# A change to a kernel

A Trainium2 kernel in raw Bass. Each change is traced through the code before it is run; then its result is given, and at the end why.

## The inputs

From the reference program:

~~~python
D_MODEL = 1024
BATCH = 1
SEQ = 1024
DEPTH = 1
DEC_BATCH = 8
DEC_SEQ = 4
PAST_LEN = 2048
PAGE_SIZE = 128
CONV_CH = 512
CONV_W = 31
N_HEADS = 8
HEAD_DIM = 64
N_KV = 2
Q_PER_KV = N_HEADS // N_KV
ROPE_DIM = HEAD_DIM // 4
ROPE_THETA = 500000.0
CMP_BLOCK = 64
SEL_BLOCK = CMP_BLOCK
N_SEL = 16
WINDOW = 512
WIN_BLOCK = 128
CMP_HID = 2 * HEAD_DIM
D_MIX = CONV_CH + N_HEADS * HEAD_DIM
COL_Q = N_HEADS * HEAD_DIM
COL_KV = 2 * N_KV * HEAD_DIM
COL_GATE = 3 * N_HEADS
D_IN = 2 * CONV_CH + COL_Q + 3 * COL_KV + COL_GATE
N_GROUPS = 4
EXPERTS_PER_GROUP = 8
N_EXPERTS = N_GROUPS * EXPERTS_PER_GROUP
TOP_K = 2
D_EXPERT = 512
MOE_CHUNK = 128
RMS_EPS = 1e-6
LN_EPS = 1e-5
NEG_INF = -1e30
ATT_SCALE = HEAD_DIM ** -0.5
kernel_name = 'hymba_conformer_nsa_hmoe_step'
~~~

The reference program's inputs, by name, type and shape:

~~~text
x_prompt: float32 [1, 1024, 1024]
x_sample: float32 [8, 4, 1024]
cache_cmp_kv: float32 [1, 160, 128, 2, 2, 64]
cache_sel_kv: float32 [1, 160, 128, 2, 2, 64]
state_win_kv: float32 [1, 8, 512, 2, 2, 64]
state_conv: float32 [1, 8, 30, 512]
page_table: int32 [8, 16]
ln1: float32 [1, 1024]
w_in: float32 [1, 1024, 2328]
conv_dw_w: float32 [1, 31, 512]
conv_dw_b: float32 [1, 512]
conv_ln_g: float32 [1, 512]
conv_ln_b: float32 [1, 512]
cmp_pos_emb: float32 [1, 64, 2, 64]
w_cmp_k1: float32 [1, 64, 64, 128]
w_cmp_k2: float32 [1, 128, 64]
w_cmp_v1: float32 [1, 64, 64, 128]
w_cmp_v2: float32 [1, 128, 64]
out_norm_conv: float32 [1, 512]
out_norm_att: float32 [1, 512]
w_out: float32 [1, 1024, 1024]
ln2: float32 [1, 1024]
w_router_group: float32 [1, 1024, 4]
w_router_expert: float32 [1, 1024, 32]
w_exp_gate: float32 [1, 32, 1024, 512]
w_exp_up: float32 [1, 32, 1024, 512]
w_exp_down: float32 [1, 32, 512, 1024]
ln_final: float32 [1024]
~~~

## The kernel

This version passes the check below. Parts that the changes do not touch are left out, as marked.

~~~python
from contextlib import ExitStack
import concourse.bass as bass
import numpy as np
from concourse import mybir
ALU = mybir.AluOpType
ACT = mybir.ActivationFunctionType
AX = mybir.AxisListType
F32 = mybir.dt.float32
I32 = mybir.dt.int32
U32 = mybir.dt.uint32
P = 128
D = 1024
SEQ = 1024
NB, NS = 8, 4
# ... lines 15 to 20 left out
KT_ = D // P
TILES = 9
NQ = 8
TOKENS = SEQ + NB * NS
# ... lines 25 to 30 left out
PAGES = PAST // PAGE
HALF = 4 * PAGES
EXPERTS, GROUPS, DE = 32, 4, 512
ROUNDS = EXPERTS
COLS = 2 * ROUNDS
# ... lines 36 to 92 left out
        self.eng, self.sem, self.count = eng, sem, count
# ... lines 94 to 97 left out
def build(nc, a):
    _, const_at, const_small = const_table()
    with ExitStack() as ctx:
        arena = ctx.enter_context(nc.sbuf_tensor("arena", [P, 52884], F32))
        ints = ctx.enter_context(nc.sbuf_tensor("ints", [P, 4 * ROUNDS + 5], I32))
        page_row = ctx.enter_context(nc.sbuf_tensor("page_row", [1, NB * PAGES], I32))[:]
        row_ints = page_row
        ps = ctx.enter_context(nc.psum_tensor("ps", [P, 8, 512], F32))
        scratch_h = nc.dram_tensor("scratch_h", [TOKENS, D], F32, kind="Internal").ap()
# ... lines 107 to 109 left out
        def sem(name):
            if name not in semaphores:
                semaphores[name] = nc.alloc_semaphore(name)
            return semaphores[name]
# ... lines 114 to 122 left out
        def flat(off, n):
            return arena[:, off:off + n]
# ... lines 125 to 129 left out
        A3 = take(4656)
# ... lines 131 to 133 left out
        def con(name, n=P):
            o, w = const_at[name]
            return CON[:n, o:o + w]
        ident = con("ident")
# ... lines 138 to 195 left out
        def load_pages(eng, cache, places, into, event, part=slice(0, 256)):
# ... lines 197 to 200 left out
        with nc.Block() as block:
            @block.sync
            def _(sp):
# ... lines 204 to 209 left out
                for t in range(TILES):
                    sp.dma_start(x_all[:rows(t), t, :], x_rows[t]).then_inc(sem(f"x_in{t}"), 16)
                    if t == 1:
                        sp.dma_start(CON, a["consts"][:, 0:const_small]).then_inc(sem("const_in"), 16)
                        sp.dma_start(gain[:, 0:D], a["ln1"].partition_broadcast(P)).then_inc(sem("ln1_in"), 16)
# ... lines 215 to 239 left out
            def _(pe):
# ... lines 241 to 315 left out
                for c in range(4):
                    pe.transpose(ps[:TAPS - 1, 0, c * P:(c + 1) * P], a_p[:, c, SEQ:SEQ + TAPS - 1], ident)
                for c in range(4):
                    mm = pe.transpose(ps[:NB * NS, 1, c * P:(c + 1) * P], a_s[:, c, TAPS - 1:, :], ident)
                mm.then_inc(sem("state_turned"), 1)
            @block.scalar
            def _(act):
                chain = Chain(act, sem("act_chain"), count["act"])
                def moments(t):
                    n = rows(t)
                    act.wait_ge(sem(f"x_in{t}"), 16)
                    chain(act.activation(p_sb[:n, 1, 0:D], x_all[:n, t, :], ACT.Square, scale=1 / 32,
# ... lines 328 to 330 left out
                    act.activation(sd[:n, t:t + 1], ms[:n, t:t + 1], ACT.Sqrt,
                                   bias=con("eps")[:n, 0:1]).then_inc(sem("sd_ready"), 1)
# ... lines 333 to 419 left out
            def _(dve):
                chain = Chain(dve, sem("dve_chain"), count["dve"])
                def normed(t):
# ... lines 423 to 427 left out
                    dve.scalar_tensor_tensor(xn[:n, t % 2, :], x_all[:n, t, :], rstd[:n, t:t + 1],
                                             gain[:n, 0:D], ALU.mult, ALU.mult).then_inc(sem("xn_ready"), 1)
# ... lines 430 to 472 left out
                def sample_taps(c):
                    o = acc_sample[c]
                    past = a_s[:, c].rearrange("p n b -> p (n b)")
                    windows = bass.AP(past.tensor, past.offset, [past.ap[0], [NB, TAPS], [1, NB * NS]])
                    chain(dve.tensor_tensor(tap_product, windows,
                                            dw[:, c, 0:TAPS].unsqueeze(2).to_broadcast([P, TAPS, NB * NS]), ALU.mult))
                    dve.sem_inc(sem("sample_tapped"), 1)
# ... lines 480 to 483 left out
                for t in range(TILES):
                    n = rows(t)
                    dve.wait_ge(sem("tm_copied"), t + 1)
                    cs = con("rope")[:n, 16 * t:16 * t + 16]
# ... lines 488 to 562 left out
        w_cmp1 = flat(A3, 8192).rearrange("p (v l h) -> p v l h", v=2, l=CMP // 2)
# ... lines 564 to 566 left out
        def cmp_pages(eng, q, odd):
            if q < 2:
                places = first_places[q, odd]
            else:
                places = page_places(eng, a["cache_cmp"], (2 * q + odd) * PAGES)
# ... lines 572 to 576 left out
            load_pages(eng, a["cache_cmp"], places, lambda k: pages[:, PAGES * b + k, :], f"cmp_page{b}")
        def cmp_bank(q, v):
            return 4 if (q, v) == (3, 1) else 4 + q
        with nc.Block() as block:
# ... lines 581 to 596 left out
            def _(pe):
                for t in range(TILES):
# ... lines 599 to 601 left out
                    for c in range(4):
                        filtered = acc_prompt[c][:, t * P:t * P + n] if t < NQ else acc_sample[c]
                        mm = pe.transpose(ps[:n, t % 4, c * P:(c + 1) * P], filtered, ident)
# ... lines 605 to 619 left out
                def blocks(q):
# ... lines 621 to 623 left out
                    for bank, to, o, m in ((0, 64 * q, 128 * q, 64), (1, 0, 512, PBLK))[:2 if q == 1 else 1]:
                        for g in range(KV):
                            pe.matmul(ps[:, bank, to:to + m], w_cmp2[:, 128 * g:128 * g + 128],
# ... lines 627 to 648 left out
            def _(act):
# ... lines 650 to 655 left out
                act.activation(csd, mv[:, :, 1], ACT.Sqrt, bias=con("eps")[:, 1:2]).then_inc(sem("conv_sd"), 1)
# ... lines 657 to 667 left out
                act.activation(csd, css, ACT.Sqrt, bias=con("eps")[:, 0:1]).then_inc(sem("conv_sd"), 1)
# ... lines 669 to 683 left out
                chain = Chain(dve, sem("dve_chain"), count["dve"])
# ... lines 685 to 740 left out
        pT = flat(A3, 3072).rearrange("p (s n) -> p s n", s=3)
        block_v = flat(A3 + 2048, 512)
        cmp_s = flat(A2b, 384).rearrange("p (s n) -> p s n", s=3)
        cmp_pT = flat(A3 + 3328, 256).rearrange("p (s n) -> p s n", s=2)
        weighted = flat(A3 + 3584, 512)
        cmp_add = flat(A3 + 4096, NQ * PBLK)
        neg_max = flat(A3 + 4224, 4)
        sums = flat(A3 + 4232, 32).rearrange("p (s w h) -> p s w h", s=2, w=2)
        small4 = flat(A3 + 4264, 64).rearrange("p (s n) -> p s n", n=16)
# ... lines 750 to 793 left out
        with nc.Block() as block:
# ... lines 795 to 800 left out
            def _(pe):
# ... lines 802 to 808 left out
                def turn_blocks(i):
# ... lines 810 to 812 left out
                    pe.transpose(ps[:, 2, 0:P], cmp_s[:, i % 3, :], ident).then_inc(sem("cmp_p_turned"), 1)
# ... lines 814 to 825 left out
                for g in range(KV):
                    mm = pe.matmul(ps[:, 5, 256 * g:256 * g + 256], con("rep_block", PBLK),
# ... lines 828 to 861 left out
                def turn(h):
                    m = keys(h // 2)
                    pe.wait_ge(sem("exp_done"), h + 1)
                    for c in range(first_chunk[h], first_chunk[h + 1]):
                        _, o, n = chunk_list[c]
                        bank_free("chunk", c)
                        for j in range(n):
                            mm = pe.transpose(ps[:, turn_bank("chunk", c), j * P:(j + 1) * P],
                                              probs_of(h, m)[:, (o + j) * P:(o + j + 1) * P], ident)
                        mm.then_inc(sem("turned"), 1)
                def values(p):
                    i, w, r = pairs[p]
                    first, m = span(i, w)
                    last = first_chunk[2 * p + 2] - 1
                    pe.wait_ge(sem("pT_act"), copied_by("act", last))
                    pe.wait_ge(sem("pT_dve"), copied_by("dve", last))
                    if r == 0 and p > 0:
                        pe.wait_ge(sem("out_copied"), p // R)
                    for j in range(m):
                        for g in range(KV):
                            mm = pe.matmul(ps[64 * g:64 * g + 64, 6, r * P:(r + 1) * P],
                                           vals[:, first + j, w, 64 * g:64 * g + 64],
                                           pT[:, (2 * p + g) % 3, j * P:(j + 1) * P],
                                           start=(j == 0), stop=(j == m - 1), tile_position=(0, 64 * g))
                    mm.then_inc(sem("valued"), 1)
                def turn_back(tile, w):
# ... lines 888 to 890 left out
                    for r in range(R):
                        mm = pe.transpose(ps[:, turn_bank("back", b), r * P:(r + 1) * P], outT[:, r * P:(r + 1) * P], ident)
# ... lines 893 to 919 left out
            def _(pool):
                for b in range(2):
                    places = page_places(pool, a["cache_sel"], HALF + b * PAGES)
                    if b == 1:
                        pool.wait_ge(sem("block_v_ready"), 1)
                    load_pages(pool, a["cache_sel"], places, lambda q: early_keys(b, q), f"sel_keys{b}", slice(0, P))
# ... lines 926 to 973 left out
            def _(dve):
                chain = Chain(dve, sem("dve_chain"), count["dve"])
                chain(dve.tensor_scalar(cmp_add, con("cmp_ok"), -NEG, NEG, ALU.mult, ALU.add))
# ... lines 977 to 981 left out
                for i in range(NQ + 1):
# ... lines 983 to 996 left out
                    if i >= 1:
# ... lines 998 to 1004 left out
                        if P * k < CMP - 1:
                            ok = con("cmp_ok")[:, PBLK * k:PBLK * k + PBLK].unsqueeze(1).to_broadcast([P, 8, PBLK])
# ... lines 1007 to 1010 left out
                def maximum(p):
# ... lines 1012 to 1014 left out
                    for g in range(KV):
                        h = 2 * p + g
                        s = scores(p, g)
                        if w == WIN and i >= 4:
                            dve.tensor_tensor(s[:, 0:P], s[:, 0:P], con("low"), ALU.add)
                        chain(dve.tensor_tensor(s[:, (m - 1) * P:m * P], s[:, (m - 1) * P:m * P], con("causal"),
# ... lines 1021 to 1052 left out
        s_sel = [flat(A3 + 2080 * half, PAST + 32) for half in range(2)]
        spare_values = flat(A2b, 2048)
        earlier, above, equal = (flat(A2b + 2048 + 512 * q, 512).rearrange("p (i j) -> p i j", i=16) for q in range(3))
        s_win = [flat(AQ + 4096 + 23 * P + 256, 544), flat(A2b + 2560, 544)]
        r5 = [A3 + 4160]
# ... lines 1058 to 1068 left out
        att_g = gain[:, D:D + 512]
# ... lines 1070 to 1073 left out
        OUT_BANK = (4, 5)
# ... lines 1075 to 1086 left out
        with nc.Block() as block:
            @block.sync
            def _(sp):
# ... lines 1090 to 1095 left out
                places = page_places(sp, a["cache_sel"], HALF + 2 * PAGES)
                sp.wait_ge(sem("s_scored"), 4)
                load_pages(sp, a["cache_sel"], places, lambda q: pages[:, 2 * PAGES + q, 0:P], "sel_keys2", slice(0, P))
                places = page_places(sp, a["cache_sel"], HALF)
# ... lines 1100 to 1102 left out
                load_pages(sp, a["cache_sel"], places, lambda q: pages[:, q, 0:P], "sel_values0", slice(P, 2 * P))
                places = page_places(sp, a["cache_sel"], HALF + 3 * PAGES)
# ... lines 1105 to 1107 left out
                load_pages(sp, a["cache_sel"], places, lambda q: pages[:, 3 * PAGES + q, P:2 * P], "sel_values3",
                           slice(P, 2 * P))
            @block.gpsimd
            def _(pool):
                places = page_places(pool, a["cache_sel"], HALF + 3 * PAGES)
                pool.wait_ge(sem("s_scored"), 4)
                load_pages(pool, a["cache_sel"], places, lambda q: pages[:, 3 * PAGES + q, 0:P], "sel_keys3", slice(0, P))
                places = page_places(pool, a["cache_sel"], HALF + 2 * PAGES)
                load_pages(pool, a["cache_sel"], places, lambda q: spare_values[:, P * q:P * q + P], "sel_values2",
                           slice(P, 2 * P))
                places = page_places(pool, a["cache_sel"], HALF + PAGES)
                load_pages(pool, a["cache_sel"], places, lambda q: pages[:, PAGES + q, 0:P], "sel_values1",
                           slice(P, 2 * P))
            @block.tensor
            def _(pe):
                def by_batch(half, bank, at, n, right, last=True):
                    for b in range(4):
                        mm = pe.matmul(ps[32 * b:32 * b + 32, bank, at:at + n], q_diag[:, 4 * half + b, :], right(b),
                                       start=True, stop=True, tile_position=(0, 32 * b))
                    return mm
                def small_scores():
# ... lines 1129 to 1133 left out
                    for half in range(2):
                        mm = pe.matmul(ps[:, ROW_BANK, 24 * half:24 * half + 24],
                                       con("pick_token", NB * NS)[:, P * half:P * half + P],
# ... lines 1137 to 1151 left out
                def importance():
                    pe.wait_ge(sem("s_cmp_normed"), 1)
                    for part in range(2):
                        for half in range(2):
                            o = 64 * part + 32 * half
                            mm = pe.matmul(ps[o:o + 32, RANK_BANK, 0:SBLK], con("of_query"), s_cmp[:, half, :],
                                           start=True, stop=True, tile_position=(0, o))
                    mm.then_inc(sem("importance"), 1)
                def spread_flags():
                    pe.wait_ge(sem("ranked"), 1)
                    pe.matmul(ps[:, RANK_BANK, 64:128], con("to_query"), flags, start=True, stop=True)\
                      .then_inc(sem("flags_spread"), 1)
                def turn(half, n):
                    if n < 4:
                        pe.wait_ge(sem("s_exp"), 3 * half + n // 2 + 1)
                        for j in range(4):
                            mm = pe.transpose(ps[:, turned_to[n], j * P:(j + 1) * P],
                                              s_sel[half][:, (4 * n + j) * P:(4 * n + j + 1) * P], ident)
                    elif n == 4:
                        pe.wait_ge(sem("s_exp"), 3 * half + 3)
                        for j in range(4):
                            mm = pe.transpose(ps[:, turned_to[n], j * P:(j + 1) * P], s_win[half][:, j * P:(j + 1) * P],
                                              ident)
                    else:
                        if half:
                            pe.wait_ge(sem("sample_out_copied"), 1)
                        pe.transpose(ps[:32, turned_to[n], 0:P], s_sel[half][:, PAST:PAST + 32], ident)
                        pe.transpose(ps[:32, turned_to[n], P:2 * P], s_win[half][:, 512:544], ident)
                        mm = pe.transpose(ps[:32, turned_to[n], 2 * P:3 * P], s_cmp[:, half, :], ident)
# ... lines 1181 to 1184 left out
                def values(half, at, terms):
                    for k, (left, right) in enumerate(terms):
                        for b in range(4):
                            o = slice(32 * b, 32 * b + 32)
                            mm = pe.matmul(ps[o, OUT_BANK[half], at:at + P], left[:, o], right(b), start=(k == 0),
                                           stop=(k == len(terms) - 1), tile_position=(0, 32 * b))
# ... lines 1191 to 1205 left out
                def turn_rows(half):
                    pe.wait_ge(sem("combined_rows"), half + 1)
                    pe.transpose(ps[:, ROW_BANK, 0:P], sample_rows, ident).then_inc(sem("sampled_turned"), 1)
# ... lines 1209 to 1229 left out
                for r in range(R):
                    mm = pe.transpose(ps[:32, ROW_BANK, r * P:(r + 1) * P], att_sT[:, r, :], ident)
                mm.then_inc(sem("sample_turned"), 1)
            def copy_turned_half(eng, copy, name, half):
                for n in range(6):
                    if turned_copier[n] == name:
                        eng.wait_ge(sem("s_turned"), 6 * half + n + 1)
                        bank = ps[:, turned_to[n], :].rearrange("p (s n) -> p s n", n=P)
                        if n == 5:
                            ins = copy(spT[:32, OWN_SEL:OWN_SEL + 3, :], bank[:32, 0:3])
                        else:
                            ins = copy(spT[:, 4 * n:4 * n + 4, :], bank)
                        ins.then_inc(sem(f"sT_{name}"), 1)
            @block.scalar
            def _(act):
# ... lines 1245 to 1254 left out
                act.activation(att_sd[:, 0:NQ], att_ss[:, 0:NQ], ACT.Sqrt, bias=con("eps")[:, 0:1])\
                   .then_inc(sem("att_sd"), 1)
                act.activation(forced, con("eps")[:, 0:1], ACT.Exp)
# ... lines 1258 to 1271 left out
            def _(dve):
                chain = Chain(dve, sem("dve_chain"), count["dve"])
# ... lines 1274 to 1279 left out
                own_head = con("own_head").unsqueeze(1).to_broadcast([P, 3, 8])
# ... lines 1281 to 1290 left out
                for part in range(2):
                    o = slice(64 * part, 64 * part + 64)
                    dve.tensor_copy(itself[o], ps[o, RANK_BANK, 16 * part:16 * part + 16])
# ... lines 1294 to 1297 left out
                chain(dve.tensor_tensor(equal, other, this, ALU.is_equal))
# ... lines 1299 to 1302 left out
                for part in range(2):
                    for half in range(2):
                        o = slice(64 * part + 32 * half, 64 * part + 32 * half + 32)
                        ins = dve.tensor_scalar(flags[o, 32 * half + 16 * part:32 * half + 16 * part + 16], rank[o],
# ... lines 1307 to 1312 left out
                def mask_scores(half):
                    own = con("own")[:, 32 * half:32 * half + 32]
# ... lines 1315 to 1327 left out
                    chain(dve.tensor_tensor(s_win[half][:, 0:512], ps[:, WIN_BANK, :], con("win"), ALU.add))
# ... lines 1329 to 1338 left out
                def combine_rows(half):
                    bank, w = ps[:, OUT_BANK[half], :], weight5[:, half]
                    dve.wait_ge(sem("sampled"), half + 1)
                    chain(dve.tensor_scalar(sample_rows, bank[:, 0:P], w[:, 0:1], None, ALU.mult))
                    for n in (1, 2):
                        ins = dve.scalar_tensor_tensor(sample_rows, bank[:, n * P:n * P + P], w[:, n:n + 1], sample_rows,
# ... lines 1345 to 1374 left out
        x_res = flat(AQ, TILES * D).rearrange("p (t n) -> p t n", n=D)
        ln2_g, final_g = gain[:, 0:D], gain[:, D + 512:2 * D + 512]
# ... lines 1377 to 1382 left out
        junk6 = flat(A3, D)
        logits = flat(A3 + 1024, TILES * 36).rearrange("p (t n) -> p t n", n=36)
        st6 = flat(A3 + 1352, 72).rearrange("p (q n) -> p q n", q=8)
        with nc.Block() as block:
            @block.sync
            def _(sp):
# ... lines 1389 to 1395 left out
                def store(t):
                    sp.wait_ge(sem("h_ready"), t + 1)
                    sp.dma_start(scratch_h[P * t:P * t + rows(t), :],
# ... lines 1399 to 1410 left out
            def _(pe):
                def turn_mix(t):
# ... lines 1413 to 1415 left out
                    for half, src in enumerate((conv, att)):
                        sv = src[:n, t, :].rearrange("p (m c) -> p c m", c=4)
                        for c in range(4):
                            mm = pe.transpose(ps[:, half, c * P:c * P + n], sv[:, c, :], ident[:n, :n])
# ... lines 1420 to 1429 left out
                def mix_last():
                    n = rows(NQ)
                    pe.wait_ge(sem("merged0"), NQ)
                    for k in range(KT_):
                        for q in range(4):
                            mm = pe.matmul(ps[n * q:n * q + n, 2, 0:256], mixT[:, NQ % 2, k, 0:n],
                                           w_out[:, k, 256 * q:256 * q + 256], start=(k == 0), stop=(k == KT_ - 1),
                                           tile_position=(0, n * q))
                    mm.then_inc(sem("last_mixed"), 1)
                def turn_h(t):
# ... lines 1440 to 1442 left out
                    for k in range(KT_):
                        mm = pe.transpose(ps[:, 4 + k // 4, (k % 4) * P:(k % 4) * P + n], hv[:, k, :], ident[:n, :n])
# ... lines 1445 to 1477 left out
            def _(act):
# ... lines 1479 to 1483 left out
                act.activation(att_sd[:n, NQ:TILES], att_ss[:n, NQ:TILES], ACT.Sqrt, bias=con("eps")[:n, 0:1])\
# ... lines 1485 to 1495 left out
                for t in range(1, TILES + 1):
                    q, n = t - 1, rows(t - 1)
                    if q == NQ:
                        act.wait_ge(sem("last_mixed"), 1)
                        for part in range(2):
                            ins = act.activation(x_res[:n, q, 256 * part:256 * part + 256],
                                                 ps[n * part:n * part + n, 2, 0:256], ACT.Copy)
# ... lines 1503 to 1507 left out
                    act.activation(st6[:n, 4, q:q + 1], st6[:n, 3, q:q + 1], ACT.Sqrt,
                                   bias=con("eps")[:n, 0:1]).then_inc(sem("x_sd"), 1)
# ... lines 1510 to 1518 left out
            def _(dve):
                chain = Chain(dve, sem("dve_chain"), count["dve"])
# ... lines 1521 to 1542 left out
                def merge_last():
                    n = rows(NQ)
                    dve.wait_ge(sem("last_mixed"), 1)
                    for part in range(2, 4):
                        ins = dve.tensor_copy(x_res[:n, NQ, 256 * part:256 * part + 256],
                                              ps[n * part:n * part + n, 2, 0:256])
# ... lines 1549 to 1591 left out
        r7 = [A3]
# ... lines 1593 to 1597 left out
        token_of = [ints[:, 0:ROUNDS + 1], ints[:, ROUNDS:2 * ROUNDS + 1]]
        row_of = [ints[:, 2 * ROUNDS + 1:3 * ROUNDS + 1], ints[:, 3 * ROUNDS + 1:4 * ROUNDS + 1]]
        wide7 = A4
        one_slot = flat(A3 + 2048, 2 * TILES * P).rearrange("p (q n) -> p q n", n=P)
        by_chunk = flat(A1 + 16384, 4 * TILES * COLS).rearrange("p (q n) -> p q n", n=2 * COLS)
        one_token, one_chunk = by_chunk[:, :, 0:COLS], by_chunk[:, :, COLS:2 * COLS]
# ... lines 1604 to 1607 left out
        both = flat(wide7 + 1152, 288).rearrange("p (t n) -> p t n", n=E_)
# ... lines 1609 to 1612 left out
        ends_le = flat(wide7 + 2912, ROUNDS * E_).rearrange("p (c e) -> p c e", e=E_)
        lane = flat(wide7 + 3936, P)
        rows_f = flat(wide7 + 4064, ROUNDS)
        empty = flat(wide7 + 4236, COLS)
        group4 = tmp7(36, 4)
        cand4 = tmp7(36, 4)
        exp4 = tmp7(36, 4)
        g_max, c_max, p_top, m1, m2, diff, inv_d, sum4 = (tmp7(TILES) for _ in range(8))
        n_large, n_small, cum, large_at, small_at, spill, shift, ones64 = (tmp7(n) for n in (32, 32, 64, 32, 32, 32, 32, 64))
        n_both = tmp7(64)
        valid7 = tmp7(TILES)
        rounds_f, half_n, excess, on_large = tmp7(1), tmp7(1), tmp7(1), tmp7(ROUNDS)
        keys_f = tmp7(ROUNDS)
        expert_f = tmp7(2 * ROUNDS + 1)
        expert_o = flat(wide7 + 4096, ROUNDS)
        destf, dest_q, dest_c = (flat(wide7 + 4128 + 2 * TILES * q, 2 * TILES) for q in range(3))
# ... lines 1629 to 1647 stand in the diff
            return eng.value_load(row_ints[0:1, 2 * ROUNDS:2 * ROUNDS + 1], min_val=1, max_val=ROUNDS)
        def expert_weights(sp):
            n_rounds = round_count(sp)
            with sp.Fori(0, ROUNDS) as i:
                with sp.If(i < n_rounds):
                    places = [sp.value_load(row_ints[0:1, bass.ds(i + s * ROUNDS, 1)], min_val=0, max_val=EXPERTS - 1)
                              for s in range(2)]
# ... lines 1655 to 1661 stand in the diff
                        sp.dma_start(w_down[s],
# ... lines 1663 to 1679 stand in the diff
                pool.wait_ge(sem(f"out_ids_ready{s}"), i + 1)
            for s in range(2):
                pool.dma_start(scratch_first[s:s + 1, :], CON[0:1, 0:16]).then_inc(sem(f"y_out{s}"), 16)
            n_rounds = round_count(pool)
            pool.wait_ge(sem("table_ready"), 1)
            for s in range(2):
                take_ids(s, 0, 0)
                gather(s)
            pool.wait_ge(sem("rows_ready"), 1)
            with pool.Fori(0, ROUNDS) as i:
                with pool.If(i < n_rounds):
# ... lines 1691 to 1698 left out
                    with pool.If(i < n_rounds):
                        take_rows(LARGE, out_l, i)
                        pool.wait_ge(sem("y_l_act"), i + 2)
                        pool.wait_ge(sem("y_l_dve"), i + 2)
                    with pool.If(i < n_rounds):
                        pool.indirect_dma_start(scratch_y, bass.IndirectOffsetOnAxis(ap=out_l.bitcast(U32), axis=0),
                                                y_l, None, bounds_check=2 * TOKENS, oob_is_err=False)\
                            .then_inc(sem("y_out0"), 16)
                        take_rows(SMALL, out_s, i)
                        pool.wait_ge(sem("y_s_dve"), i + 2)
                        pool.wait_ge(sem("y_out0"), i * 16 + 32)
                    with pool.If(i < n_rounds):
                        pool.indirect_dma_start(scratch_y2, bass.IndirectOffsetOnAxis(ap=out_s.bitcast(U32), axis=0),
                                                y_s, None, bounds_check=4 * TOKENS + 1, oob_is_err=False)\
                            .then_inc(sem("y_out1"), 16)
            for s in range(2):
                pool.wait_ge(sem(f"y_out{s}"), n_rounds * 16 + 16)
                pool.wait_ge(sem(f"xg_in{s}"), n_rounds * 16 + 16)
        def expert_products(pe):
            def turn_large(n):
                pe.wait_ge(sem("xg_in0"), n * 16 + 16)
                v = xg_l.rearrange("p (m k) -> p k m", k=KT_)
                for k in range(KT_):
# ... lines 1722 to 1730 stand in the diff
                    mm = pe.matmul(ps[:, bank, :], xgT_l[:, k, :], w[LARGE][:, k, :],
                                   start=(k == 0), stop=(k == KT_ - 1))
# ... lines 1733 to 1740 stand in the diff
            n_rounds = round_count(pe)
            pe.wait_ge(sem("table_ready"), 1)
            turn_large(0)
            pe.wait_ge(sem("xg_in1"), 16)
            turn_small()
            with pe.Fori(0, ROUNDS) as i:
                with pe.If(i < n_rounds):
                    pe.wait_ge(sem("xgT_l_act"), i + 1)
                    pe.wait_ge(sem("xgT_l_dve"), i + 1)
                    pe.wait_ge(sem("y_l_act"), i + 1)
# ... lines 1751 to 1755 left out
                    pe.wait_ge(sem("xgT_s"), i + 1)
# ... lines 1757 to 1763 left out
                    for q in range(4):
                        mm = pe.transpose(ps[:, 6, q * P:(q + 1) * P], v[:, q // 2, q % 2, :], ident)
# ... lines 1766 to 1769 left out
                    for k in range(2):
                        mm = pe.transpose(ps[:, 7, k * P:(k + 1) * P], v[:, k, :], ident)
                    mm.then_inc(sem("hid_s_turned"), 1)
                    pe.wait_ge(sem("xg_in1"), i * 16 + 32)
                    pe.wait_ge(sem("hidT_l"), i + 1)
                    pe.wait_ge(sem("w_down_in0"), i * 16 + 16)
                    for half in range(2):
                        for q in range(4):
                            mm = pe.matmul(ps[:, half, :], hidT_l[:, q // 2, q % 2, :],
                                           w_down[LARGE][:, q // 2, q % 2, 512 * half:512 * half + 512],
# ... lines 1780 to 1784 left out
                    for q in range(4):
                        for half in range(2):
                            mm = pe.matmul(ps[HF * half:HF * half + HF, 2, :],
                                           hidT_s[:, q % 2, HF * (q // 2):HF * (q // 2) + HF],
                                           w_down[SMALL][:, q // 2, q % 2, 512 * half:512 * half + 512],
                                           start=(q == 0), stop=(q == 3), tile_position=(0, HF * half))
                    mm.then_inc(sem("downed1"), 1)
        def expert_silu(act):
# ... lines 1793 to 1796 left out
            def copy_small(n):
                act.wait_ge(sem("xg_turned1"), n + 2)
                act.activation(xgT_s.rearrange("p k n -> p (k n)"), ps[:, 3, :], ACT.Copy).then_inc(sem("xgT_s"), 1)
            act.sem_inc(sem("y_l_act"), 1)
# ... lines 1801 to 1803 left out
            with act.Fori(0, ROUNDS) as i:
                with act.If(i < n_rounds):
# ... lines 1806 to 1808 left out
                    act.activation(hid_s, ps[:, 2, 0:HH], ACT.Silu).then_inc(sem("silu_s"), 1)
# ... lines 1810 to 1819 left out
        def expert_copies(dve):
# ... lines 1821 to 1824 left out
            for name in ("y_l_dve", "y_s_dve"):
                dve.sem_inc(sem(name), 1)
            n_rounds = round_count(dve)
            copy_large(0)
            with dve.Fori(0, ROUNDS) as i:
                with dve.If(i < n_rounds):
# ... lines 1831 to 1835 left out
                    dve.tensor_tensor(hid_s, hid_s, ps[:, 3, 0:HH], ALU.mult).then_inc(sem("hid_s"), 1)
# ... lines 1837 to 1839 left out
                    dve.tensor_copy(hidT_s.rearrange("p k n -> p (k n)"), ps[:, 7, 0:HH]).then_inc(sem("hidT_s"), 1)
# ... lines 1841 to 1846 left out
        with nc.Block() as block:
            @block.sync
            def _(sp):
                o, w = const_at["lane"]
                sp.dma_start(lane, a["consts"][:, o:o + w]).then_inc(sem("lane_in"), 16)
                expert_weights(sp)
            @block.tensor
            def _(pe):
                for name in ("upped0", "upped1", "downed0", "downed1", "xg_turned0", "xg_turned1"):
                    pe.sem_inc(sem(name), 1)
                pe.wait_ge(sem("counted"), 1)
                fb = both.rearrange("p t n -> p (t n)")
                pe.matmul(ps[:, 0, 0:288], con("before"), fb, start=True, stop=True)
                pe.matmul(ps[:, 1, 0:288], con("ones"), fb, start=True, stop=True).then_inc(sem("prefixed"), 1)
# ... lines 1861 to 1868 stand in the diff
            def _(act):
                act.wait_ge(sem("group_shifted"), 1)
# ... lines 1871 to 1878 stand in the diff
                chain = Chain(dve, sem("dve_chain"), count["dve"])
                def wide(v, n):
                    return v.unsqueeze(2).to_broadcast([P, TILES, n])
                def each(v):
                    return v.unsqueeze(1).to_broadcast([P, TILES, E_])
                def first_max(out, vals_, top, order, n):
                    c = cand4 if n == G_ else cand
                    chain(dve.tensor_reduce(top, vals_, AX.X, ALU.max))
                    chain(dve.tensor_tensor(c, vals_, wide(top, n), ALU.is_equal))
                    chain(dve.tensor_tensor(c, c, con(order).unsqueeze(1).to_broadcast([P, TILES, n]), ALU.mult))
                    chain(dve.tensor_reduce(c_max, c, AX.X, ALU.max))
                    chain(dve.tensor_tensor(out, c, wide(c_max, n), ALU.is_equal))
# ... lines 1891 to 1904 left out
                chain(dve.tensor_scalar(valid7, con("token"), float(TOKENS), None, ALU.is_lt))
# ... lines 1906 to 1920 left out
                steps = con("steps").rearrange("p (h k) -> p h k", h=2)
# ... lines 1922 to 1933 left out
                chain(dve.tensor_scalar(on_large, con("chunk")[:, 0:ROUNDS], half_n, None, ALU.is_lt))
# ... lines 1935 to 1937 left out
                ids0 = con("chunk", 1)[:, 0:ROUNDS]
                ends, keys0 = ends_le[0:1], keys_f[0:1].unsqueeze(2).to_broadcast([1, ROUNDS, E_])
                def first_expert(out, key, last):
                    chain(dve.tensor_scalar(keys_f[0:1], ids0, key, None, ALU.add))
                    chain(dve.tensor_tensor(ends, last.unsqueeze(1).to_broadcast([1, ROUNDS, E_]), keys0, ALU.is_le))
                    chain(dve.tensor_reduce(out, ends, AX.X, ALU.add))
                first_expert(expert_f[0:1, 0:ROUNDS], con("chunk", 1)[:, 0:1], cum[0:1, 0:E_])
                first_expert(expert_f[0:1, ROUNDS:2 * ROUNDS], all_large[0:1], cum[0:1, E_:2 * E_])
# ... lines 1946 to 1949 left out
                chain(dve.tensor_tensor(expert_f[0:1, 0:ROUNDS], expert_f[0:1, 0:ROUNDS], expert_o[0:1], ALU.add))
                chain(dve.tensor_scalar(expert_f[0:1, 0:2 * ROUNDS], expert_f[0:1, 0:2 * ROUNDS], float(E_ - 1), None,
                                        ALU.min))
                chain(dve.tensor_copy(expert_f[0:1, 2 * ROUNDS:2 * ROUNDS + 1], rounds_f[0:1]))
                dve.tensor_copy(row_ints[0:1, 0:2 * ROUNDS + 1], expert_f[0:1, 0:2 * ROUNDS + 1])\
# ... lines 1955 to 1959 left out
                chain(dve.tensor_scalar(excess, excess, float(ROUNDS), None, ALU.add))
# ... lines 1961 to 1964 left out
                chain(dve.tensor_scalar(shift, shift, float(ROUNDS), float(P), ALU.add, ALU.mult))
# ... lines 1966 to 1978 left out
                chunks7 = con("chunk").unsqueeze(1).to_broadcast([P, 2 * TILES, COLS])
                def every(v, n):
                    return v.unsqueeze(2).to_broadcast([P, 2 * TILES, n])
                chain(dve.tensor_tensor(one_chunk, chunks7, every(dest_q, COLS), ALU.is_le))
                chain(dve.tensor_reduce(dest_c, one_chunk, AX.X, ALU.add))
                chain(dve.tensor_scalar(dest_c, dest_c, -1.0, None, ALU.add))
                chain(dve.tensor_tensor(one_chunk, chunks7, every(dest_c, COLS), ALU.is_equal))
                for j in range(2):
                    o = slice(j * TILES, (j + 1) * TILES)
                    chain(dve.tensor_tensor(one_token[:, o], one_chunk[:, o],
                                            con("token").unsqueeze(2).to_broadcast([P, TILES, COLS]), ALU.mult))
                    dve.scalar_tensor_tensor(one_chunk[:, o], one_chunk[:, o], float(1 + j * TOKENS),
                                             one_token[:, o], ALU.mult, ALU.add)
                chain(dve.scalar_tensor_tensor(dest_q, dest_c, -float(P), destf, ALU.mult, ALU.add))
                dve.wait_ge(sem("lane_in"), 16)
                dve.tensor_tensor(one_slot, lane.unsqueeze(1).to_broadcast([P, 2 * TILES, P]),
                                  every(dest_q, P), ALU.is_equal).then_inc(sem("one_hots"), 1)
                dve.memset(ints[:, 2 * ROUNDS:2 * ROUNDS + 1], 0)
# ... lines 1997 to 2014 stand in the diff
            def _(pool):
                expert_rows(pool)
        YS = 3
        y_rows = flat(A1, YS * 2048).rearrange("p (s j n) -> p s j n", s=YS, j=2)
        final = flat(A1 + YS * 2048, 2048).rearrange("p (s n) -> p s n", s=2)
        junk9 = flat(A1 + YS * 2048 + 2048, D)
        st9 = flat(A1 + YS * 2048 + 3072, 48).rearrange("p (q n) -> p q n", n=16)
        sd9, rs9, ms9 = st9[:, 0, :], st9[:, 1, :], st9[:, 2, :]
        with nc.Block() as block:
            @block.sync
            def _(sp):
                for t in range(TILES):
# ... lines 2027 to 2029 left out
                    for j in range(2):
                        o = 1 + j * TOKENS + P * t
# ... lines 2032 to 2043 left out
                chain = Chain(dve, sem("dve_chain"), count["dve"])
# ... lines 2045 to 2063 left out
            def _(act):
                chain = Chain(act, sem("act_chain"), count["act"])
                for t in range(TILES):
# ... lines 2067 to 2070 left out
                    act.activation(sd9[:n, t:t + 1], ms9[:n, t:t + 1], ACT.Sqrt, bias=con("eps")[:n, 0:1])\
                       .then_inc(sem("sd9_ready"), 1)
OUT_SHAPES = {
    "out0": (SEQ, D), "out1": (NB * NS, D),
# ... lines 2075 to 2077 left out
def kernel(**inputs):
# ... lines 2079 to 2095 left out
    q = w[:, D:D + 512].reshape(D, KV, R, HD).transpose(0, 2, 1, 3).reshape(D, 512)
    kv = w[:, D + 512:D + 1280].reshape(D, 3, KV, 2, HD).transpose(0, 1, 3, 2, 4).reshape(D, 768)
    d["w_in"] = np.concatenate([w[:, :D], q, kv, w[:, D + 1280:]], axis=1)
# ... lines 2099 to 2126 left out
    shapes = [(1, SEQ, D), (NB, NS, D), (1, 1, SEQ, KV, 2, HD), (1, NB, NS, KV, 2, HD),
# ... lines 2128 to 2136 left out
~~~

## The check

Each version is built for the chip and then run in the instruction-level simulator with its race detector on. The run must end, and the outputs must be finite and agree with the reference within bounds. A version can fail by a data race, a semaphore race, a deadlock, NaN or inf, wrong values, a read of memory that it has not written, or a refusal by the build. The simulator fills memory that was never written with NaN and refuses most reads of bytes that still belong to an earlier tile. The race detector takes semaphore waits and drains, with what follows from them, as order. Queue order serves between TensorE's matmuls and transposes, except in the row-tile case below; on another engine it does not order a compute instruction's write after an earlier compute instruction's read, whatever the distance. It also counts as data races, when nothing orders them, two engines on one PSUM bank and 32-partition quadrant, reads included; two matmuls from different row tiles of one tiling mode into one bank and quadrant; and two Pool instructions in which different Q7 cores both read or both write the same 16 partitions, the cores being counted from each operand's start partition. A wait on an engine's compute instruction covers its earlier compute instructions. Most reads of SBUF or PSUM bytes last written under another tensor's name are refused, padding included.

## Change 1, to the kernel above

~~~diff
--- before.py
+++ after.py
@@ -1629,19 +1629,21 @@
         LARGE, SMALL = 0, 1
         w_gate = [flat(A2 + 12288 * s, 4096).rearrange("p (k n) -> p k n", k=KT_) for s in range(2)]
         w_up = [flat(A2 + 12288 * s + 4096, 4096).rearrange("p (k n) -> p k n", k=KT_) for s in range(2)]
+        w_rows = ("a (p k) n -> (a p) k n", "a (h p k) n -> (a p) h k n")
         w_down = [flat(A2 + 12288 * s + 8192, 4096).rearrange("p (h k n) -> p h k n", h=2, k=2) for s in range(2)]
         HF = P // 2
-        xg_l, xg_s = flat(A3, D), flat(A3 + 1024, D)[0:HF]
+        xg_l, xg_s = flat(A3, D), flat(A3 + 1024, D // 2)
         xgT_l = flat(A3 + 2048, D).rearrange("p (k n) -> p k n", k=KT_)
-        xgT_s = flat(A3 + 3072, D // 2).rearrange("p (k n) -> p k n", k=KT_)
+        xgT_s = flat(A3 + 3072, D // 2).rearrange("p (k n) -> p k n", k=KT_ // 2)
         hid_l, hid_s = flat(A4, DE), flat(A4 + 512, DE // 2)
         hidT_l = flat(A4 + 768, DE).rearrange("p (h k n) -> p h k n", h=2, k=2)
         hidT_s = flat(A4 + 1280, DE // 2).rearrange("p (k n) -> p k n", k=2)
         y_l, y_s = flat(A4 + 1536, D), flat(A4 + 2560, D // 2)
         ID = 4 * ROUNDS + 1
-        ids_l, ids_s = ints[:, ID:ID + 1], ints[0:HF, ID + 1:ID + 2]
+        ids_l, ids_s = ints[:, ID:ID + 1], ints[:, ID + 1:ID + 2]
         out_l, out_s = ints[:, ID + 2:ID + 3], ints[:, ID + 3:ID + 4]
         scratch_y2 = scratch_y.rearrange("r (h n) -> (r h) n", h=2)
+        scratch_h2 = scratch_h.rearrange("r (h n) -> (r h) n", h=2)
         HH = DE // 2
         def round_count(eng):
             eng.wait_ge(sem("plan_ready"), 1)
@@ -1655,7 +1657,10 @@
                     for s, e in enumerate(places):
                         sp.wait_ge(sem(f"upped{s}"), i + 1)
                         for w, name in ((w_gate, "w_gate"), (w_up, "w_up")):
-                            sp.dma_start(w[s], a[name][bass.ds(e, 1)].rearrange("a (p k) n -> (a p) k n", k=KT_))\
+                            rows_of = a[name][bass.ds(e, 1)].rearrange(w_rows[s], k=KT_) if s == LARGE else \
+                                a[name][bass.ds(e, 1)].rearrange(w_rows[s], h=2, k=KT_ // 2)
+                            into = w[s] if s == LARGE else w[s].rearrange("p (h k) n -> p h k n", h=2)
+                            sp.dma_start(into, rows_of)\
                               .then_inc(sem(f"{name}_in{s}"), 16)
                     for s, e in enumerate(places):
                         sp.wait_ge(sem(f"downed{s}"), i + 1)
@@ -1663,17 +1668,17 @@
                                      a["w_down"][bass.ds(e, 1)].rearrange("a (h p k) n -> (a p) h k n", h=2, k=2))\
                           .then_inc(sem(f"w_down_in{s}"), 16)
         def expert_rows(pool):
-            places = ((xg_l, ids_l), (xg_s, ids_s))
+            places = ((xg_l, ids_l, scratch_h, TOKENS - 1), (xg_s, ids_s, scratch_h2, 2 * TOKENS - 1))
             def take_ids(s, c, n):
                 ids = places[s][1]
                 pool.tensor_copy(ids, token_of[s][0:ids.shape[0], bass.ds(c, 1)]).then_inc(sem(f"ids_ready{s}"), 1)
                 pool.wait_ge(sem(f"xg_turned{s}"), n + 1)
                 pool.wait_ge(sem(f"ids_ready{s}"), n + 1)
             def gather(s):
-                into, ids = places[s]
-                pool.indirect_dma_start(into, None, scratch_h,
+                into, ids, table, last = places[s]
+                pool.indirect_dma_start(into, None, table,
                                         bass.IndirectOffsetOnAxis(ap=ids.bitcast(U32), axis=0),
-                                        bounds_check=TOKENS - 1, oob_is_err=False)\
+                                        bounds_check=last, oob_is_err=False)\
                     .then_inc(sem(f"xg_in{s}"), 16)
             def take_rows(s, ids, i):
                 pool.tensor_copy(ids, row_of[s][:, bass.ds(i, 1)]).then_inc(sem(f"out_ids_ready{s}"), 1)
@@ -1722,9 +1727,9 @@
                     mm = pe.transpose(ps[:, 4 + k // 4, (k % 4) * P:(k % 4 + 1) * P], v[:, k, :], ident)
                 mm.then_inc(sem("xg_turned0"), 1)
             def turn_small():
-                v = xg_s.rearrange("p (m k) -> p k m", k=KT_)
-                for k in range(KT_):
-                    mm = pe.transpose(ps[:, 3, k * HF:(k + 1) * HF], v[:, k, :], ident[:HF, :HF])
+                v = xg_s.rearrange("p (m k) -> p k m", k=KT_ // 2)
+                for k in range(KT_ // 2):
+                    mm = pe.transpose(ps[:, 3, k * P:(k + 1) * P], v[:, k, :], ident)
                 mm.then_inc(sem("xg_turned1"), 1)
             def project_large(w, bank):
                 for k in range(KT_):
@@ -1733,8 +1738,9 @@
                 return mm
             def project_small(w, bank):
                 for k in range(KT_):
+                    part, q = k // (KT_ // 2), k % (KT_ // 2)
                     for h in range(2):
-                        mm = pe.matmul(ps[HF * h:HF * h + HF, bank, 0:HH], xgT_s[:, k, :],
+                        mm = pe.matmul(ps[HF * h:HF * h + HF, bank, 0:HH], xgT_s[:, q, HF * part:HF * part + HF],
                                        w[SMALL][:, k, HH * h:HH * h + HH], start=(k == 0), stop=(k == KT_ - 1),
                                        tile_position=(0, HF * h))
                 return mm
@@ -1861,8 +1867,12 @@
                 pe.wait_ge(sem("one_hots"), 1)
                 for q in range(2 * TILES):
                     n = rows(q % TILES)
-                    mm = pe.matmul(ps[:, 2, 0:2 * COLS], one_slot[:n, q, :], by_chunk[:n, q, :],
-                                   start=(q == 0), stop=(q == 2 * TILES - 1))
+                    of_chunk = by_chunk[:n, q, :].rearrange("p (a s c) -> p s a c", a=2, s=2)
+                    pe.matmul(ps[:, 2, 0:COLS], one_slot[:n, q, :], of_chunk[:, LARGE],
+                              start=(q == 0), stop=(q == 2 * TILES - 1))
+                    for h in range(2):
+                        mm = pe.matmul(ps[HF * h:HF * h + HF, 3, 0:COLS], one_slot[:n, q, 0:HF], of_chunk[:, SMALL],
+                                       start=(q == 0), stop=(q == 2 * TILES - 1), tile_position=(0, HF * h))
                 mm.then_inc(sem("table_made"), 1)
                 expert_products(pe)
             @block.scalar
@@ -1871,8 +1881,6 @@
                 act.activation(exp4, exp4, ACT.Exp).then_inc(sem("group_exp"), 1)
                 act.wait_ge(sem("diff_ready"), 1)
                 act.activation(diff, diff, ACT.Exp).then_inc(sem("diff_exp"), 1)
-                act.wait_ge(sem("small_rows"), 1)
-                act.dma_start(rows_f[HF:P, :], rows_f[0:HF, :]).then_inc(sem("rows_doubled"), 16)
                 expert_silu(act)
             @block.vector
             def _(dve):
@@ -1997,18 +2005,20 @@
                 dve.memset(xg_l, 0.0)
                 chain(dve.memset(xg_s, 0.0))
                 dve.wait_ge(sem("table_made"), 1)
-                chain(dve.tensor_scalar(empty, ps[:, 2, COLS:2 * COLS], 0.0, 8.0 * TOKENS, ALU.is_equal, ALU.mult))
+                empty2 = empty.rearrange("p (s c) -> p s c", s=2)
+                chain(dve.tensor_scalar(empty2, ps[:, 2:4, ROUNDS:COLS], 0.0, 8.0 * TOKENS, ALU.is_equal, ALU.mult))
                 chain(dve.memset(empty[0:1, :], 0.0))
-                dve.tensor_tensor(ints[:, 0:2 * ROUNDS], empty, ps[:, 2, 0:COLS], ALU.add).then_inc(sem("table_ready"), 1)
-                chain(dve.tensor_tensor(rows_f[0:HF], empty[0:HF, ROUNDS:COLS], ps[0:HF, 2, COLS + ROUNDS:2 * COLS],
-                                        ALU.add))
-                dve.tensor_scalar(rows_f[0:HF], rows_f[0:HF], 2.0, None, ALU.mult).then_inc(sem("small_rows"), 1)
-                dve.tensor_tensor(row_of[LARGE], empty[:, 0:ROUNDS], ps[:, 2, COLS:COLS + ROUNDS], ALU.add)\
+                chain(dve.tensor_tensor(rows_f, empty2[:, SMALL], ps[:, 3, 0:ROUNDS], ALU.add))
+                dve.tensor_tensor(ints[:, 0:ROUNDS], empty2[:, LARGE], ps[:, 2, 0:ROUNDS], ALU.add)
+                chain(dve.tensor_scalar(ints[:, ROUNDS:2 * ROUNDS], rows_f, 2.0, con("upper"), ALU.mult, ALU.add))
+                dve.sem_inc(sem("table_ready"), 1)
+                chain(dve.tensor_tensor(rows_f, empty2[:, SMALL], ps[:, 3, ROUNDS:COLS], ALU.add))
+                dve.tensor_tensor(row_of[LARGE], empty2[:, LARGE], ps[:, 2, ROUNDS:COLS], ALU.add)\
                    .then_inc(sem("large_rows"), 1)
                 dve.wait_ge(sem("large_rows"), 1)
                 dve.wait_ge(sem("table_ready"), 1)
-                dve.wait_ge(sem("rows_doubled"), 16)
-                dve.tensor_scalar(row_of[SMALL], rows_f, con("upper"), None, ALU.add).then_inc(sem("rows_ready"), 1)
+                dve.tensor_scalar(row_of[SMALL], rows_f, 2.0, con("upper"), ALU.mult, ALU.add)\
+                   .then_inc(sem("rows_ready"), 1)
                 dve.wait_ge(sem("rows_ready"), 1)
                 expert_copies(dve)
             @block.gpsimd
~~~

### Trace

**Step 1. Inventory of the diff.**
- Layout hunk: `w_rows` is added. `xg_s` becomes [128, 512] at A3+1024, `xgT_s` becomes [128, 4, 128], `ids_s` takes 128 partitions, and `scratch_h2` is a half-row view.
- `expert_weights`: the SMALL gate and up loads use the pattern `(h p k)`.
- `expert_rows`: `places` carries a table and a bound.
- `turn_small`: four 128x128 transposes into bank 3.
- `project_small`: lhsT is `xgT_s[:, q, 64*part:64*part+64]`.
- Table matmuls: LARGE goes to bank 2 columns 0:64, SMALL to bank 3 columns 0:64, on two column tiles.
- ACT: the `small_rows` wait and the `rows_doubled` DMA go.
- DVE: `empty2`, `rows_f`, the ids and `row_of` are computed from banks 2 and 3.

**Step 2. Do gathered halves meet the right weights?** Row 2r+h of `scratch_h2` is half h of token r. Partition 5 holds half 0 of slot 5 and partition 69 holds half 1 of it. `v = xg_s.rearrange("p (m k) -> p k m", k=4)` gives element 4m+k. After the transposes `xgT_s[m, q, j]` is element 4m+q of half j//64. In `project_small`, k=0 gives part 0, q 0; k=5 gives part 1, q 1, element 512+4m+1; k=7 gives part 1, q 3. The weight load puts row 512h+4p+k at index 4h+k of partition p, and k=5 gives 512+4p+1. They match. The merge `(a p)` has a=1, and the `w_down` load has the same form, so nothing is merged across h.

**Step 3. Sizes.** Four transposes of 128 columns fill 512 fp32, one bank. ACT's `copy_small` moves `ps[:, 3, :]` into 4*128 = 512 columns. `xg_s` ends at A3+1536, short of `xgT_l` at A3+2048. DVE's memset covers all 128 partitions of `xg_s`, so rows skipped by the gather hold written bytes.

**Step 4. Table layout.** `by_chunk[:n, q, :]` has 128 columns: tokens 0:64, rows 64:128. With a=2, s=2, c=32, `of_chunk[:, LARGE]` is token columns 0:32 followed by row columns 64:96. Bank 2 therefore has tokens in 0:32 and rows in 32:64, and bank 3 the same for SMALL. `ps[:, 2:4, ROUNDS:COLS]` is [128, 2, 32], the shape of `empty2`. The moving operand has two free dimensions against a flat 64-column output; the counts agree, and the Trainium skill does not say that the shapes must match. The output fits one bank.

**Step 5. Do the accumulation groups disturb one another?** At q=0 `start` clears bank 2 in all quadrants, bank 3 in quadrants 0 and 1 (h=0), then bank 3 in quadrants 2 and 3 (h=1). The PSUM page makes the zero region bank by written quadrant, so the three groups are disjoint. At q=8 and q=17, n is 32, and every output still comes from row tile 0. No second row tile appears.

**Step 6. Empty slots.** An unused SMALL slot gets 8*1056 = 8448, doubled to 16896 or 16897, above 2*1056-1 = 2111, so the gather skips it. Partition 0 has `empty` zeroed and gathers row 0. For output, partition 0 writes row 0 of `scratch_y2`, and partition 64 holds 16897, above 4225, and is skipped. Final reads begin at row 1 of `scratch_y`. A used slot 0 has its row number on partition 0 and partition 64 alike. For LARGE with index ROUNDS, the prefetch would read the first SMALL column; large values are out of bounds and the rest fetch finite rows that no round uses.

**Step 7. Removed wait pair.** `small_rows` was incremented by DVE and awaited by ACT; `rows_doubled` was incremented by the DMA and awaited by DVE. All four ends go. `rows_ready` still has its increment and its pool wait.

**Step 8. DVE order.** `rows_f` for ids is chained before its use. The unchained LARGE ids write is covered by the chain on the next op, so `dve.sem_inc(sem("table_ready"), 1)` follows both id writes. The second `rows_f` write comes after the chained read of the first.

**Step 9. Who writes bank 3 next, and is that held off?** After `table_ready` is incremented, DVE still issues `chain(dve.tensor_tensor(rows_f, empty2[:, SMALL], ps[:, 3, ROUNDS:COLS], ALU.add))`, a read of bank 3 in all four quadrants. PE's path is `pe.wait_ge(sem("table_ready"), 1)`, `turn_large(0)` with its wait on `xg_in0` at 16, `pe.wait_ge(sem("xg_in1"), 16)`, then `turn_small()`, which writes `ps[:, 3, 0:512]` and overwrites columns 32:64.

Could `xg_in1` carry the DVE read? Pool waits for `table_ready`, runs `take_ids(s, 0, 0)` whose waits are `xg_turned{s}` at 1 (PE's initial increment) and `ids_ready{s}` at 1 (pool's own), then gathers. Its `rows_ready` wait stands after both gathers. `round_count` waits for `plan_ready`, an earlier event. None of these follows the bank 3 read.

**Step 10. Was bank 2 exposed likewise?** DVE's later read of `ps[:, 2, ROUNDS:COLS]` also follows `table_ready`. But PE first writes bank 2 inside the round, after `pe.wait_ge(sem("xgT_l_dve"), i + 1)`. DVE supplies that in `expert_copies`, called after its `rows_ready` wait. So bank 2 is ordered. The first `turn_small()` stands before the round loop and has no such wait. The gather's latency makes an actual overlap unlikely in time, but latency is not an ordering edge.

**Step 11. Weighing.** Indices, weight layout, bounds and accumulation groups hold. The fault is a missing order between DVE's read of bank 3 for the row numbers and PE's first small transposes. Its missing edge is the same on every schedule, and between two engines the detector counts only semaphore and drain order. The 3-D moving operand leaves a small doubt about the build. The forecast is a data race on PSUM bank 3.

Verdict before the run: it fails with a data race (chance of passing: 6 in 100).

### Result

The version failed with a data race.

~~~text
PsumBankConflict: PSUM bank conflict (core 0): PE WRITE(ps) and the earlier DVE READ(ps) both use PSUM bank 3, partitions 0-31, and nothing orders them: the earlier instruction is DVE instruction #1175 and engine PE is only synchronized with DVE instructions through #1174.
Prior Instruction I-12675 : DVE TensorTensor out=[dt.float32@arena_set+41098:[[52884, 128], [1, 32]]] in=[dt.float32@arena_set+41302:[[52884, 128], [1, 32]], dt.float32@ps_set+1568:[[4096, 128], [1, 32]]] op=AluOpType.add  update:S[dve_chain]++1
Current Instruction I-12266 :  PE Matmult wait:S[xg_in1]>=16 out=[dt.float32@ps_set+1536:[[4096, 128], [1, 128]]] in=[dt.float32@arena_set:[[52884, 128], [1, 128]], dt.float32@arena_set+33402:[[52884, 128], [4, 128]]] start_tensor_calc=True stop_tensor_calc=True is_transpose=True tile_size=(128, 128) tile_position=(0, 0) 
~~~

## Trying a fix

Step 9 found this fault. DVE #1175 is `chain(dve.tensor_tensor(rows_f, empty2[:, SMALL], ps[:, 3, ROUNDS:COLS], ALU.add))`; PE's transpose in the first `turn_small()` writes bank 3 knowing DVE only through #1174, because `table_ready` is incremented too early. The increment must follow the chained read.

~~~diff
--- before.py
+++ after.py
@@ -2012,6 +2012,6 @@
                 dve.tensor_tensor(ints[:, 0:ROUNDS], empty2[:, LARGE], ps[:, 2, 0:ROUNDS], ALU.add)
                 chain(dve.tensor_scalar(ints[:, ROUNDS:2 * ROUNDS], rows_f, 2.0, con("upper"), ALU.mult, ALU.add))
+                chain(dve.tensor_tensor(rows_f, empty2[:, SMALL], ps[:, 3, ROUNDS:COLS], ALU.add))
                 dve.sem_inc(sem("table_ready"), 1)
-                chain(dve.tensor_tensor(rows_f, empty2[:, SMALL], ps[:, 3, ROUNDS:COLS], ALU.add))
                 dve.tensor_tensor(row_of[LARGE], empty2[:, LARGE], ps[:, 2, ROUNDS:COLS], ALU.add)\
                    .then_inc(sem("large_rows"), 1)
~~~

Both bank 3 reads finish before `table_ready` rises, so PE's first small transposes follow them. Counts are unchanged, and the moved read depends on neither PE nor Pool after the table, so no wait cycle appears. The later bank 2 read is still held off by `xgT_l_dve`. The remaining risk is a fault in the round loop, such as a size or an order in left-out lines, that the first message hid. Chance of passing: 87 in 100.

The patched version passed the check.

The run confirms that raising `table_ready` after the chained row-number read closes the race, and the check found no second fault behind it; the patched version was not run on a chip. The patch cures the fault. The forecast's "Both bank 3 reads" is miscounted: DVE reads bank 3 three times, the first for `empty2`. The patch gives up the possible overlap of the moved read with Pool's id copies. A PE wait for `rows_ready` before the first `turn_small()` would also order it.

## Why change 1 failed

The deciding rule is order by bank and quadrant, reads included; it stands in the check's description and on the Trainium skill's PSUM page. Before the change the whole table lay in bank 2, which PE next writes inside a round, behind a wait that DVE serves after its `rows_ready` wait.

On a chip the order is missing too. An overlap would be a `PSUM_COLLISION`, and an earlier PE write would spoil row numbers. The gather's latency makes either unlikely; not run.

The trace in hindsight. The forecast was right. Step 9 decided it, by following Pool through `take_ids` and `gather` and finding no wait that covers the read. Step 10 rightly said why bank 2 was safe, and that still holds for the row-number read of bank 2 that the patched version leaves after `table_ready`. The lines that raise `xgT_l_dve` are left out above, so that part rests on the printed wait, on the place of `copy_large(0)` and on the patched run.

The run closes the doubt of steps 4 and 11 over the 3-D moving operand: the build accepted it, and the patched version keeps it. That version also keeps the weight layout, the doubled ids and the bounds of steps 2 and 6. Step 6's LARGE prefetch leans on partly left-out loop lines. Step 10's remark that an overlap is unlikely is an estimate.

To carry over. When a change moves data that one engine still reads into another PSUM bank, find the later accesses of that bank by other engines in the same quadrants, reads included. Check that each is ordered after the last read, by a wait on its own path or through other engines; a semaphore raised between the reads does not cover the reads after it.
